# A change to a kernel

A Trainium2 kernel in raw Bass. Each change is traced through the code before it is run; then its result is given, and at the end why.

## The inputs

From the reference program:

~~~python
D_MODEL = 1024
BATCH = 1
SEQ = 256
DEPTH = 1
RMS_EPS = 1e-6
NEG_INF = -1e30
POOL_WIDTH = D_MODEL // 2
POOL_WINDOWS = (2, 4, 8, 16)
POOL_GROUPS = len(POOL_WINDOWS)
POOL_GW = POOL_WIDTH // POOL_GROUPS
RWKV_HEAD_DIM = 64
RWKV_WIDTH = D_MODEL // 2
RWKV_HEADS = RWKV_WIDTH // RWKV_HEAD_DIM
DECAY_LORA = 32
AAA_LORA = 32
GATE_LORA = 96
RWKV_GN_EPS = 64e-5
NSA_HEAD_DIM = 64
NSA_WIDTH = D_MODEL
NSA_HEADS = NSA_WIDTH // NSA_HEAD_DIM
NSA_KV_HEADS = 4
NSA_GROUP = NSA_HEADS // NSA_KV_HEADS
NSA_KV_WIDTH = NSA_KV_HEADS * NSA_HEAD_DIM
N_NSA_BRANCHES = 3
CMP_BLOCK = 32
CMP_STRIDE = 16
CMP_HIDDEN = 256
SLC_BLOCK = 64
N_SELECT = 8
WINDOW = 512
NSA_Q_BLOCK = 64
FORCE_BONUS = 1e3
N_BUCKETS = 32
MAX_EXACT = 16
MAX_DISTANCE = 128
N_BRANCHES = 3
POOL_COLS = POOL_WIDTH
RWKV_COLS = 3 * RWKV_WIDTH + DECAY_LORA + AAA_LORA + GATE_LORA
NSA_COLS = NSA_WIDTH + 2 * N_NSA_BRANCHES * NSA_KV_WIDTH + N_NSA_BRANCHES * NSA_HEADS
N_GROUPS = 4
EXPERTS_PER_GROUP = 8
~~~

The reference program's inputs, by name, type and shape:

~~~text
x: float32 [1, 256, 1024]
rel_bias: float32 [32, 16]
norm_mix: float32 [1, 1024]
w_in: float32 [1, 1024, 4816]
pool_w: float32 [1, 4, 128, 128]
pool_scale: float32 [1, 512]
rw_mu: float32 [1, 1696]
rw_w0: float32 [1, 512]
rw_w_up: float32 [1, 32, 512]
rw_a0: float32 [1, 512]
rw_a_up: float32 [1, 32, 512]
rw_g_up: float32 [1, 96, 512]
rw_k_k: float32 [1, 512]
rw_k_a: float32 [1, 512]
rw_r_k: float32 [1, 8, 64]
rw_gn_w: float32 [1, 512]
rw_gn_b: float32 [1, 512]
cmp_pos_k: float32 [1, 32, 64]
cmp_w1_k: float32 [1, 2048, 256]
cmp_w2_k: float32 [1, 256, 64]
cmp_pos_v: float32 [1, 32, 64]
cmp_w1_v: float32 [1, 2048, 256]
cmp_w2_v: float32 [1, 256, 64]
w_branch: float32 [1, 2048, 1024]
w_merge: float32 [1, 1024, 3072]
b_merge: float32 [1, 3072]
w_out: float32 [1, 1024, 1024]
norm_ffn: float32 [1, 1024]
w_router_grp: float32 [1, 1024, 4]
b_router_grp: float32 [1, 4]
w_router_exp: float32 [1, 1024, 32]
b_router_exp: float32 [1, 32]
w_exp_gate: float32 [1, 32, 1024, 256]
w_exp_up: float32 [1, 32, 1024, 256]
w_exp_down: float32 [1, 32, 256, 1024]
norm_final: float32 [1024]
~~~

## The kernel

This version passes the check below. Parts that the changes do not touch are left out, as marked.

~~~python
import math
from contextlib import ExitStack
import numpy as np
import concourse.bass as bass
from concourse import mybir
F32 = mybir.dt.float32
ALU = mybir.AluOpType
ACT = mybir.ActivationFunctionType
AXX = mybir.AxisListType.X
P = 128
D = 1024
S = 256
NT = S // P
KD = D // P
PW = 512
RW = 512
RH = 8
NH, NG = 16, 4
DH = 64
NCMP, CSTRIDE, CBLOCK = 15, 16, 32
NB = 32
E, EPG, NGRP = 32, 8, 4
DE = 256
CH = 64
# ... lines 25 to 44 left out
GANG = 4
NGANG = E // GANG
CAP = 32
GCH = 12
# ... lines 49 to 65 stand in the diff
        out[name] = (at, at + n)
        at += n
    return out, at
PARAMS, NPARAMS = columns([
    ("g_mix", 8), ("g_ffn", 8), ("mu", 14), ("w0", 4), ("a0", 4), ("k_k", 4), ("k_a", 4), ("r_k", 4),
    ("gn_w", 4), ("gn_b", 4), ("pool_scale", 4), ("b_merge", 24),
# ... lines 72 to 78 stand in the diff
LEAD_CONSTS = CONSTS["flip"][0]
def t5_bucket(dist):
# ... lines 81 to 84 left out
def constants():
    c = np.zeros((P, NCONSTS), np.float32)
    def put(name, a):
        lo, hi = CONSTS[name]
        c[:a.shape[0], lo:hi] = a.reshape(a.shape[0], hi - lo)
    r = np.arange(P)
# ... lines 91 to 103 stand in the diff
                                  np.where(dist < 0, NEG, 0.0)[None]]))
    put("eye64", np.eye(P)[:, :DH] + np.eye(P)[:, DH:])
# ... lines 106 to 112 left out
def build_layer(nc, x, params, consts, front, experts, g_final, out, bias_rows):
    ctx = ExitStack()
    with ctx:
# ... lines 116 to 119 left out
        def like(ap, shape):
            return ap.to_broadcast(shape)
        ring = sb("ring", [P, RING * SLOT])
# ... lines 123 to 127 left out
        rawf = sb("raw", [P, 4 * (S + 1)])
# ... lines 129 to 131 left out
        t2 = sb("t2", [P, 4, S])
        t3 = sb("t3", [P, 4, S])
# ... lines 134 to 140 left out
        def pr(name, rows=P):
            lo, hi = PARAMS[name]
            return par[0:rows, lo:hi]
        def cn(name, rows=P):
            lo, hi = CONSTS[name]
            return con[0:rows, lo:hi]
# ... lines 147 to 153 stand in the diff
        ar = arbk[:, 0:8, :].rearrange("p c t -> p (c t)").rearrange("p (m i j t) -> p m i j t", m=4, i=2, j=2)
        bf = arbk[:, 8:12, :]
        kf = arbk[:, 12:16, :]
        kshift = yT[:, 8:16, :].rearrange("p (b g) t -> p b g t", b=2)
# ... lines 158 to 169 stand in the diff
        ysq = t3[:, 0:2, :].rearrange("p c t -> p (c t)")
# ... lines 171 to 181 left out
        cprob = [xf[:, lo:lo + NH * n].rearrange("p (h n) -> p h n", h=NH)
                 for lo, n in ((1580, 7), (1024, NCMP))]
# ... lines 184 to 190 stand in the diff
        xn = mix[:, 0:8, :].rearrange("p c t -> p (c t)").rearrange("p (i d) -> p i d", i=2)
# ... lines 192 to 211 left out
        def rt(name):
            lo, hi = rt_at[name]
# ... lines 214 to 219 left out
        bank_free = [sem(f"bank_free{b}") for b in range(8)]
# ... lines 221 to 227 stand in the diff
            "tok_ready", "w_ready", "rhs_ready", "xu_ready", "gn_ready", "gsig_ready", "router_exp",
# ... lines 229 to 235 stand in the diff
            "state_ready", "ynorm_ready", "yrw_ready", "gated", "merged_ready", "sum_ready", "router_in",
# ... lines 237 to 245 left out
        plan = {}
        nth = ordinal()
        def hand(name, b):
            assert name not in plan
            plan[name] = (b, nth(b))
# ... lines 251 to 270 left out
        hand("ks", 0)
# ... lines 272 to 287 stand in the diff
                hand(f"rx{i}0", 5), hand(f"rx{i}1", 6)
# ... lines 289 to 313 stand in the diff
        hand("cs0", 2), hand("cs1", 3)
        for step, name, b in zip(RWKV_STEPS, ("kw", "vs", "vw"), (1, 2, 3)):
            hand_early(step), hand_late(step)
            if name == "vw":
                hand("s00", 0), hand("s01", 1)
# ... lines 319 to 326 stand in the diff
            for x in gate_share(s):
                if x % (2 * KD) == 0:
# ... lines 329 to 331 left out
        for n, (g, u) in enumerate(UNITS):
# ... lines 333 to 344 left out
            hand(f"pT{g}{u}", 2)
# ... lines 346 to 365 stand in the diff
        hand("places", 5)
        before_loop = [nth(b) for b in range(8)]
        def full(eng, name):
            b, n = plan[name]
            eng.wait_ge(bank_full[b], n + 1)
            return bank[b]
        def chainer(eng, own):
            count = {}
            def chain(ins, name=None, hold=True):
                name = name or own
                count[name] = count.get(name, 0) + 1
                ins.then_inc(q[name], 1)
                if hold:
                    eng.wait_ge(q[name], count[name])
# ... lines 380 to 383 left out
        def _(sp):
# ... lines 385 to 394 left out
            sp.wait_ge(q["win_row"], 1)
# ... lines 396 to 417 left out
        def _(pe):
            def begin(name):
                b, n = plan[name]
                if n:
                    pe.wait_ge(bank_free[b], n)
                return bank[b]
            def end(ins, name):
                ins.then_inc(bank_full[plan[name][0]], 1)
# ... lines 426 to 548 left out
            def values(name, c):
                w = chunk(c).rearrange("p (k c) -> p k c", k=KD)
                o = begin(name)
                for i in range(NT):
                    for k in range(KD):
                        last = mm(o[:, i * 256:(i + 1) * 256], hT[:, k, i * P:(i + 1) * P], w[:, k, :], k, KD)
# ... lines 555 to 560 stand in the diff
                    if i == 0:
                        pe.wait_ge(q["rwkv_ready"], 1)
# ... lines 563 to 595 stand in the diff
                    pe.wait_ge(q["fc_ready"], n + 1)
                    pe.wait_ge(q["state_zeroed"], 1)
                    if n:
                        pe.wait_ge(q["state_ready"], n)
                    if n < NCH - 1:
                        o = begin(f"st{i}{which}")
                        for h in range(RH):
                            m, p = h // 2, h % 2
                            rows = slice(64 * p, 64 * p + 64)
# ... lines 605 to 607 left out
                elif kind == "finish":
                    pe.wait_ge(q["lora_g_ready"], 1)
                    o = begin(f"gup{i}")
                    for m in range(4):
# ... lines 612 to 651 stand in the diff
                    for m in range(4):
                        for flip in range(2):
                            for product in range(3):
                                for c in range(2):
                                    p = (c + flip) % 2
                                    h = 2 * m + p
                                    rows = slice(64 * c, 64 * c + 64)
                                    hs = slice(h * DH, (h + 1) * DH)
                                    oo = fbank[c][64 * p:64 * p + 64, m * P + (64 if product else 0):][:, 0:DH]
                                    left, right = ((rhs[rows, h, 0, :], btok[rows, hs]),
                                                   (btok[rows, hs], rhs[rows, h, 1, :]),
                                                   (ktok[rows, hs], vrow[rows, hs]))[product]
                                    last = pe.matmul(oo, left, right, start=(product < 2), stop=(product != 1))
                                    if m == 3 and flip == 1 and product == 2:
# ... lines 666 to 671 stand in the diff
                        for m in range(4):
                            last = pe.matmul(yb[64 * c:64 * c + 64, m * DH:(m + 1) * DH],
# ... lines 674 to 677 left out
                elif kind == "finish":
# ... lines 679 to 707 stand in the diff
                for hp in range(2):
# ... lines 709 to 757 left out
            def gate_matmuls(share):
                for x in share:
                    j, m, k = x // (2 * KD), x // KD % 2, x % KD
                    w = chunk(C_GATE + j).rearrange("p (k c) -> p k c", k=KD)
                    o = begin(f"mg{j}") if m == k == 0 else bank[plan[f"mg{j}"][0]]
                    last = mm(o[:, m * S:(m + 1) * S], w[:, k, m * P:(m + 1) * P], hT[:, k, :], k, KD)
                    if m == 1 and k == KD - 1:
                        end(last, f"mg{j}")
                        pe_take()
# ... lines 767 to 769 left out
            for n, (g, u) in enumerate(UNITS):
# ... lines 771 to 793 left out
                if u == 5:
                    end(last, f"o{g}")
# ... lines 796 to 810 stand in the diff
                for b in BRANCHES:
# ... lines 812 to 821 left out
                                      yT[:, (8 if b == 2 else 0) + k0 + k, :], k, nk)
# ... lines 823 to 830 stand in the diff
                for i in tiles:
# ... lines 832 to 845 left out
            def route(n):
                pe.wait_ge(q["hT_ready"], 2 + n + 1)
# ... lines 848 to 935 left out
            def dense_experts():
                with pe.Fori(0, NGANG) as gang:
# ... lines 938 to 940 left out
                    for i in range(NT):
# ... lines 942 to 948 left out
                        for half in range(2):
                            pe.wait_ge(q["hid_ready"], gang * 8 + (4 * i + 2 * half + 2))
                            pe.wait_ge(bank_free[4 + half], gang * 2 + (before_loop[4 + half] + i))
# ... lines 952 to 957 left out
                        for n in range(2):
                            pe.wait_ge(bank_free[6 + n], gang * 2 + (before_loop[6 + n] + i))
# ... lines 960 to 966 left out
                    pe.sem_inc(taken, GCH)
# ... lines 968 to 972 left out
        def _(pool):
            pool.memset(rawf[:, :], 0.0).then_inc(q["raw_zeroed"], 1)
            pool.memset(state[:, 0, :, :], 0.0).then_inc(q["state_zeroed"], 1)
            pool.wait_ge(q["lead_loaded"], 32)
            def inverse_root(n, lo, hi):
                pool.wait_ge(q["rms_in"], n + 1)
                pool.tensor_tensor(stat[:, 8 + lo:8 + hi], stat[:, lo:hi], cn("neghalf")[:, lo:hi], ALU.pow)\
                    .then_inc(q["root_ready"], 1)
            for i in range(NT):
                inverse_root(i, i, i + 1)
# ... lines 983 to 1004 stand in the diff
                    inverse_root((2 + n) * NT + i, i, i + 1)
        @block.scalar
        def _(act):
            def copy(o, i_, scale=1.0):
                return act.activation(o, i_, ACT.Copy, scale=scale)
            def flat(o):
                return o[:, :].rearrange("p (a t) -> p a t", a=2)
            count = {}
            def give(ins, name, job):
                count[name] = count.get(name, 0) + 1
                ins.then_inc(q[name], 1)
                act.wait_ge(q[name], count[name])
                act.sem_inc(bank_free[plan[job][0]], 1)
# ... lines 1018 to 1028 left out
            act.wait_ge(q["raw_zeroed"], 1)
# ... lines 1030 to 1083 left out
            def keys(b, name):
                act.wait_ge(q["keys_zeroed"], 2)
# ... lines 1086 to 1107 left out
            act.wait_ge(q["keys_zeroed"], 4)
            for p in range(2):
                ins = copy(kcb[64 * p:64 * p + 64, p, :], b0[64 * p:64 * p + 64, 0:60])
            give(ins, "cmp_kv_ready", "kcb")
# ... lines 1112 to 1141 stand in the diff
                        give(copy(rhs[:, 4 * n:4 * n + 4, :, :], b0[:, :].rearrange("p (h j v) -> p h j v", h=4, j=2)),
                             "xu_ready", f"xu{i}{n}")
                elif kind == "finish":
                    b0 = full(act, f"yT{i}")
                    for m in range(4):
# ... lines 1147 to 1161 stand in the diff
                nb, w = (4, P) if u < 2 else (2, S)
# ... lines 1163 to 1172 left out
            def gate_tanh(gates):
                for j in gates:
                    b0 = full(act, f"mg{j}")
                    for m in range(2):
                        c = 8 + 8 * (j % 3) + 2 * (j // 3) + m
                        ins = act.activation(gsig[j][:, m, :], b0[:, m * S:(m + 1) * S], ACT.Tanh,
                                             bias=halves[:, c:c + 1], scale=0.5)
                    give(ins, "gsig_ready", f"mg{j}")
# ... lines 1181 to 1211 left out
            act.wait_ge(q["nsa_ready"], NG)
            act.dma_start(tok[:, :, :], x.rearrange("(i p) d -> p i d", p=P)).then_inc(q["x_again"], 16)
            def first_gang(s):
# ... lines 1215 to 1227 stand in the diff
            act.wait_ge(q["gated"], NGATE)
            for s in (4, 5, 11):
                first_gang(s)
            act.wait_ge(q["merged_ready"], 4)
            act.dma_start(gfin, g_final).then_inc(q["gfin_loaded"], 16)
            for i in range(NT):
                act.wait_ge(q["root_ready"], 2 * NT + i + 1)
                copy(xn[:, i, :], tok[:, i, :], scale=stat[:, 8 + i:9 + i]).then_inc(q["xn2_ready"], 1)
# ... lines 1236 to 1241 left out
            def gathered_experts():
                with act.Fori(0, NGANG) as gang:
                    act.wait_ge(q["wsel_turned"], gang + 1)
                    copy(wselT, bank[3][:, 2 * P:4 * P].rearrange("p (i t) -> p i t", i=2)).then_inc(q["wselT_ready"], 1)
# ... lines 1246 to 1248 left out
                    copy(ghidT, bank[3][:, 0:2 * P].rearrange("p (f s) -> p f s", f=2)).then_inc(q["ghidT_ready"], 1)
                    for n in range(2):
                        act.wait_ge(q["downed"], gang * 2 + n + 1)
                        copy(ydown[:, n * 512:(n + 1) * 512], bank[4 + n][:, :]).then_inc(q["ydown_ready"], 1)
# ... lines 1253 to 1269 left out
        def _(dve):
            chain = chainer(dve, "dve_chain")
            def flat(o):
                return o[:, :].rearrange("p (a t) -> p a t", a=2)
            def tt(o, a, b, op):
                return dve.tensor_tensor(o, a, b, op)
            def ts(o, a, s1, s2, op0, op1=None):
# ... lines 1277 to 1281 left out
            def row_roots(src, summed=False, first=False):
                for i in range(NT):
                    total = stat[:, 16 + i:17 + i]
# ... lines 1285 to 1325 left out
            dve.sem_inc(q["raw_used"], 1)
            dve.sem_inc(q["mix_ready"], 1)
# ... lines 1328 to 1354 left out
                dve.sem_inc(q["raw_used"], 1)
# ... lines 1356 to 1369 left out
            for m in range(4):
                for c in range(NCH):
                    cs = slice(c * CH, (c + 1) * CH)
                    chain(dve.tensor_tensor_scan(t2[:, m, cs], cn("ones")[:, 0:CH], t1[:, m, cs], 0.0, ALU.mult, ALU.add),
                          hold=(m == 3 and c == 3))
# ... lines 1375 to 1452 left out
            def logits(g, u):
# ... lines 1454 to 1466 left out
                dve.sem_inc(bank_free[plan[f"s{g}{u}"][0]], 1)
            def gated(g, u):
# ... lines 1469 to 1481 left out
                    chain(tt(sm, sm, gate_t[:, 1, c0 + br:c0 + br + 7:6], ALU.mult))
# ... lines 1483 to 1520 stand in the diff
                        chain(tt(fc[:, c, :, 0, :], bv[:, :, 0, :], like(cn("eye64")[:, None, :], [P, 4, DH]), ALU.add),
                              hold=False)
                        chain(dve.tensor_copy(fc[:, c, :, 1, :], bv[:, :, 1, :]), "fc_ready")
                        dve.sem_inc(bank_free[plan[f"fc{i}{c}"][0]], 1)
                elif kind == "scan":
                    n = 2 * i + which
                    if n < NCH - 1:
# ... lines 1528 to 1531 left out
                        dve.sem_inc(bank_free[plan[f"st{i}{which}"][0]], 1)
# ... lines 1533 to 1535 left out
                elif kind == "finish":
# ... lines 1537 to 1541 left out
                    dve.sem_inc(bank_free[plan[f"gup{i}"][0]], 1)
            def group_norm(i):
                yv = ynorm.rearrange("p (m j v) -> p m j v", m=4, j=2)
                for p in range(2):
                    b0 = full(dve, f"y{i}{p}")
                    chain(dve.tensor_copy(yv[:, :, p, :], b0[:, 0:4 * DH].rearrange("p (m v) -> p m v", m=4)))
                    dve.sem_inc(bank_free[plan[f"y{i}{p}"][0]], 1)
# ... lines 1549 to 1558 left out
                dve.wait_ge(q["root_ready"], roots[0])
# ... lines 1560 to 1567 left out
            for n, (g, u) in enumerate(UNITS):
# ... lines 1569 to 1574 left out
                    gated(*UNITS[n + 1])
# ... lines 1576 to 1583 stand in the diff
                    b0 = full(dve, f"mb{n}{b}")
                    o = macc if at == 0 else mtmp
                    chain(stt(o, gsig[3 * n + b], 1.0, flat(b0), ALU.add, ALU.mult), "gated")
                    dve.sem_inc(bank_free[plan[f"mb{n}{b}"][0]], 1)
# ... lines 1588 to 1592 left out
            def sum_turned(n):
# ... lines 1594 to 1596 left out
                dve.sem_inc(bank_free[plan[f"hT2{n}"][0]], 1)
            for n in range(4):
# ... lines 1599 to 1601 left out
                dve.sem_inc(bank_free[plan[f"out{n}"][0]], 1)
# ... lines 1603 to 1611 left out
            for i in range(NT):
                dve.wait_ge(q["root_ready"], roots[0] - NT + 1 + i)
# ... lines 1614 to 1652 left out
            at = place[:, :, 0:E]
# ... lines 1654 to 1658 left out
            def seat(gang):
                slots = like(cn("falling")[:, None, 0:CAP], [P, GANG, CAP])
# ... lines 1661 to 1737 left out
def kernel(**inputs):
# ... lines 1739 to 1744 left out
    def put(name, v):
        lo, hi = PARAMS[name]
# ... lines 1747 to 1774 left out
    for c0, at, n in ((C_K, r0 + RW, 2), (C_R, r0, 2), (C_V, r0 + 2 * RW, 2), (C_KC, n0 + 1024, 1), (C_VC, n0 + 1280, 1),
                      (C_Q[0], n0, 2), (C_Q[2], n0 + 512, 2), (C_KS, n0 + 1536, 1), (C_KW, n0 + 2048, 1), (C_VS, n0 + 1792, 1),
                      (C_VW, n0 + 2304, 1), (C_POOL, 0, 2)):
# ... lines 1778 to 1803 left out
    rows = nc.dram_tensor("bias_rows", (NH, 384), F32, kind="Internal").ap()
# ... lines 1805 to 1807 left out
~~~

## The check

Each version is built for the chip and then run in the instruction-level simulator with its race detector on. The run must end, and the outputs must be finite and agree with the reference within bounds. A version can fail by a data race, a semaphore race, a deadlock, NaN or inf, wrong values, a read of memory that it has not written, or a refusal by the build. The simulator fills memory that was never written with NaN and refuses most reads of bytes that still belong to an earlier tile.

## Change 1, to the kernel above

~~~diff
--- before.py
+++ after.py
@@ -49,17 +49,16 @@
 RWKV_STEPS = []
 for _i in range(NT):
     RWKV_STEPS += [("turn", _i, 0)] + ([("finish", _i - 1, 0)] if _i else [])
-    RWKV_STEPS += [("products", _i, _half) for _half in range(2)]
-    for _grp in range(2):
-        RWKV_STEPS += [("seed", _i, (_grp, 0))] + [("level", _i, (_grp, _n)) for _n in range(5)]
+    RWKV_STEPS += [("products", _i, 0), ("seed", _i, 0)] + [("level", _i, _n) for _n in range(5)]
     RWKV_STEPS += [("solve", _i, 0), ("local", _i, 0), ("scan", _i, 0), ("scan", _i, 1)]
 RWKV_STEPS += [("finish", NT - 1, 0)]
 BRANCHES = (2, 0, 1)
 UNITS = [(_g, _u) for _g in range(NG) for _u in range(6)]
 BEFORE = 4
 DURING = BEFORE + NG + len(UNITS)
-NGATE, NEARLY = 12, 4
-LAST = len(RWKV_STEPS) - 1
+NGATE, NEARLY = 12, 8
+RWKV_STEPS += [None] * (DURING - len(RWKV_STEPS))
+assert len(RWKV_STEPS) == DURING
 def columns(parts):
     at, out = 0, {}
     for name, n in parts:
@@ -72,7 +71,7 @@
     ("lora_up", RW), ("g_up", RW), ("pool_w", PW), ("w2_k", 2 * DH), ("w2_v", 2 * DH),
     ("pos_k", 16), ("pos_v", 16), ("rel", NH), ("b_router", NGRP + E)])
 CONSTS, NCONSTS = columns([
-    ("ident", P), ("neghalf", 8), ("flip", P), ("headsum", P), ("intra", 4 * P), ("level", 6 * P),
+    ("ident", P), ("neghalf", 8), ("flip", P), ("headsum", P), ("intra", 4 * CH), ("level", 6 * CH),
     ("onehot", 384), ("eye64", DH), ("count", 4 * 16), ("ones", P), ("earlier", P),
     ("falling", E)])
 LEAD_PARAMS = PARAMS["lora_up"][0]
@@ -91,13 +90,12 @@
     put("ident", np.eye(P))
     put("flip", np.eye(P)[::-1])
     put("headsum", (r[:, None] // DH == r[None, :] // DH) * 1.0)
-    same = r[:, None] // CH == r[None, :] // CH
-    before, upto = same & (r[:, None] < r[None, :]), same & (r[:, None] <= r[None, :])
+    sc, tc = (r % CH)[:, None], np.arange(CH)[None, :]
+    before, upto = sc < tc, sc <= tc
     put("intra", np.concatenate([before, upto, before, upto], 1) * 1.0)
     level = []
     for n in (1, 2, 4, 8, 16, 32):
-        level.append((r[:, None] // (2 * n) == r[None, :] // (2 * n))
-                     & (r[:, None] % (2 * n) < n) & (r[None, :] % (2 * n) >= n))
+        level.append((sc // (2 * n) == tc // (2 * n)) & (sc % (2 * n) < n) & (tc % (2 * n) >= n))
     put("level", np.concatenate(level, 1) * 1.0)
     dist = 255 - np.arange(384)
     put("onehot", np.concatenate([(np.arange(NB)[:, None] == t5_bucket(dist)[None, :]) * 1.0,
@@ -147,7 +145,7 @@
         ident = cn("ident")
         spare = ring[:, FRING * SLOT:RING * SLOT]
         bias = spare[:, 0:4096].rearrange("p (h m) -> p h m", h=NH)
-        amat = spare[:, 4096:8192].rearrange("p (h j t) -> p h j t", h=RH, j=4)
+        amat = spare[:, 4096:6144].rearrange("p (h j t) -> p h j t", h=RH, j=4)
         qT = spare[:, 8192:10240].rearrange("p (m t) -> p m t", m=8)
         kT = spare[:, 10240:14336].rearrange("p (q b g t) -> p q b g t", q=2, b=2, g=NG)
         window = arbk[:, :, :]
@@ -158,12 +156,12 @@
         btok = t1[:, 0:2, :].rearrange("p c t -> p (c t)")
         ktok = t1[:, 2:4, :].rearrange("p c t -> p (c t)")
         vrow = t2[:, 0:2, :].rearrange("p c t -> p (c t)")
-        lmask = t2[:, 2:4, :].rearrange("p c t -> p (c t)").rearrange("p (h t) -> p h t", h=4)
-        xinv = t3[:, 0:2, :].rearrange("p c t -> p (c t)").rearrange("p (h t) -> p h t", h=4)
-        zinv = [rawf[:, g * 512:(g + 1) * 512].rearrange("p (h t) -> p h t", h=4) for g in range(2)]
-        winv = t3[:, 2:4, :].rearrange("p c t -> p (c t)").rearrange("p (h t) -> p h t", h=4)
+        lmask = [t2[:, 2:4, :].rearrange("p c t -> p (c t)").rearrange("p (h t) -> p h t", h=RH),
+                 rawf[:, 512:1024].rearrange("p (h t) -> p h t", h=RH)]
+        xinv = t3[:, 0:2, :].rearrange("p c t -> p (c t)").rearrange("p (h t) -> p h t", h=RH)
+        zinv = rawf[:, 0:512].rearrange("p (h t) -> p h t", h=RH)
+        winv = t3[:, 2:4, :].rearrange("p c t -> p (c t)").rearrange("p (h t) -> p h t", h=RH)
         rhs = mix[:, 0:4, :].rearrange("p c t -> p (c t)").rearrange("p (h j v) -> p h j v", h=RH, j=2)
-        padded = t3[:, :, :].rearrange("p c t -> p (c t)").rearrange("p (m q n) -> p m q n", m=2, q=2)
         bonus = mix[:, 4:8, :]
         fc = t3[:, :, :].rearrange("p c t -> p (c t)").rearrange("p (c m j v) -> p c m j v", c=2, m=4, j=2)
         ynorm = t2[:, 2:4, :].rearrange("p c t -> p (c t)")
@@ -184,7 +182,7 @@
         cprobT = xf[0:NCMP, 0:1024].rearrange("p (i h t) -> p i h t", i=2, h=4)
         astat = small[:, 64:128]
         gsig = [spare[:, lo:lo + 512].rearrange("p (m t) -> p m t", m=2)
-                for lo in list(range(14336, 14336 + 512 * NEARLY, 512)) + list(range(0, 4096, 512))]
+                for lo in list(range(14336, 16384, 512)) + list(range(6144, 8192, 512)) + list(range(0, 2048, 512))]
         merged = arbk[:, 0:8, :]
         macc = t2[:, 0:2, :]
         mtmp = t2[:, 2:4, :]
@@ -221,7 +219,7 @@
         names = [
             "lead_loaded", "small_loaded", "x_loaded0", "x_loaded1", "x_again", "stored", "gfin_loaded",
             "win_stored", "win_ready",
-            "raw_zeroed", "keys_zeroed", "padded_zeroed", "padded_ready", "root_ready", "lmask_ready", "state_zeroed",
+            "raw_zeroed", "keys_zeroed", "root_ready", "lmask_ready", "state_zeroed",
             "raw_ready", "gate_tanh", "lora_w_ready", "lora_g_tanh", "kshift_ready", "bias_ready", "q_ready",
             "k_ready", "v_ready", "u_ready", "gx_ready", "gelu_tanh", "decay_tanh", "rate_tanh", "kk_root",
             "hidT_ready", "cmp_kv_ready", "decay_exp", "cexp_ready", "cprobT_ready", "exp_ready", "probT_ready",
@@ -229,7 +227,7 @@
             "silu_tanh", "hidT2_ready", "gtanh_ready", "wselT_ready", "ghidT_ready",
             "ydown_ready",
             "gathered", "wsel_turned", "gate_up", "hid_turned", "downed", "scattered",
-            "halves_ready", "rms_in", "xn_ready", "hT_ready", "hT_odd_ready", "xn2_ready", "raw_used", "mix_ready", "win_row", "gates_ready",
+            "halves_ready", "rms_in", "xn_ready", "hT_ready", "hT_odd_ready", "y_local", "xn2_ready", "raw_used", "mix_ready", "win_row", "gates_ready",
             "xcmp_ready", "pool_ready", "kk_sq_ready", "kk_max", "gelu_in", "gelu_ready", "log_ready",
             "lora_g_ready", "pool_out", "bonus_ready", "rwkv_ready", "cexp_in", "cprob_ready", "exp_in",
             "prob_ready", "nsa_ready", "amat_ready", "z_ready", "x_ready", "rx_ready", "fc_ready",
@@ -272,16 +270,17 @@
         hand("kcb", 7), hand("vcb", 6)
         hand("bonus0", 4), hand("bonus1", 5)
         def hand_early(step):
+            if step is None:
+                return
             kind, i, which = step
             if kind == "turn":
                 hand(f"tok{i}0", 5), hand(f"tok{i}1", 6)
             elif kind == "finish":
                 hand(f"gup{i}", 6)
             elif kind == "products":
-                for h in range(4 * which, 4 * which + 2):
-                    hand(f"A{i}{h}", 5 + h % 3)
+                hand(f"A{i}00", 5), hand(f"A{i}01", 6)
             elif kind == "level":
-                hand("W%d%d%d" % (i, *which), 5)
+                hand(f"W{i}{which}", 5)
             elif kind == "solve":
                 hand(f"w0{i}", 5)
             elif kind == "local":
@@ -289,25 +288,28 @@
             elif kind == "scan" and 2 * i + which < NCH - 1:
                 hand(f"st{i}{which}", 5)
         def hand_late(step):
+            if step is None:
+                return
             kind, i, which = step
             if kind == "turn":
                 hand(f"tok{i}2", 7), hand(f"atok{i}", 5)
             elif kind == "finish":
                 hand(f"yT{i}", 5)
             elif kind == "products":
-                for h in range(4 * which + 2, 4 * which + 4):
-                    hand(f"A{i}{h}", 5 + h % 3)
+                hand(f"A{i}10", 7), hand(f"A{i}11", 5)
             elif kind == "seed":
-                hand("XZ%d%d" % (i, which[0]), 6)
+                hand(f"XZ{i}", 6)
             elif kind == "level":
-                if which[1] < 4:
-                    hand("X%d%d%d" % (i, *which), 6)
-                hand("Z%d%d%d" % (i, *which), 7)
+                if which < 4:
+                    hand(f"X{i}{which}", 6)
+                hand(f"Z{i}{which}", 7)
             elif kind == "solve":
                 hand(f"xu{i}0", 6), hand(f"xu{i}1", 7)
             elif kind == "local":
                 hand(f"fc{i}0", 5), hand(f"fc{i}1", 7)
         def hand_after(step):
+            if step is None:
+                return
             kind, i, which = step
             if kind == "local":
                 hand(f"y{i}0", 6), hand(f"y{i}1", 7)
@@ -319,8 +321,10 @@
             hand(name, b)
         hand_early(RWKV_STEPS[3]), hand_late(RWKV_STEPS[3])
         def gate_share(s):
-            total, slots = NEARLY * 2 * KD, DURING - BEFORE
-            return range(total * s // slots, total * (s + 1) // slots)
+            slots = DURING - BEFORE
+            j = s * NEARLY // slots
+            lo, hi = -(-slots * j // NEARLY), -(-slots * (j + 1) // NEARLY)
+            return range(2 * KD * j + 2 * KD * (s - lo) // (hi - lo), 2 * KD * j + 2 * KD * (s + 1 - lo) // (hi - lo))
         def gates_done(s):
             return [x // (2 * KD) for x in gate_share(s) if x % (2 * KD) == 2 * KD - 1] if s >= 0 else []
         def hand_gates(s):
@@ -346,20 +350,11 @@
             hand_late(step)
             hand_gates(next(slot))
             hand_after(step)
-        beside = {NEARLY + j: step for j, step in enumerate(RWKV_STEPS[DURING:LAST])}
-        beside[NGATE - 1] = RWKV_STEPS[LAST]
         for j in range(NEARLY, NGATE):
-            if j in beside:
-                hand_early(beside[j])
             hand(f"mg{j}", j % 4)
-            if j in beside and j < NGATE - 1:
-                hand_late(beside[j])
-                hand_after(beside[j])
         for n in range(4):
             for at, b in enumerate(BRANCHES):
                 hand(f"mb{n}{b}", (3 * n + at) % 4)
-                if n == at == 0:
-                    hand_late(beside[NGATE - 1])
         hand("out0", 6), hand("out1", 7), hand("hT20", 0)
         hand("out2", 6), hand("hT21", 1), hand("router", 4)
         hand("out3", 7), hand("hT22", 2), hand("hT23", 3)
@@ -555,6 +550,8 @@
                 end(last, name)
                 pe_take()
             def early(step):
+                if step is None:
+                    return
                 kind, i, which = step
                 ts = slice(i * P, (i + 1) * P)
                 if kind == "turn":
@@ -563,33 +560,27 @@
                     for w_, src in enumerate((bf, kf)):
                         turned(f"tok{i}{w_}", [src[:, m, ts] for m in range(4)])
                 elif kind == "products":
-                    products(i, range(4 * which, 4 * which + 2))
+                    products(i, 0)
                 elif kind == "level":
-                    grp, n = which
-                    turn_ = 2 * i + grp
-                    pe.wait_ge(q["x_ready"], 5 * turn_ + n + 1)
-                    pe.wait_ge(q["lmask_ready"], 6 * turn_ + n + 2)
-                    o = begin(f"W{i}{grp}{n}")
-                    for h in range(4):
-                        last = pe.matmul(o[:, h * P:(h + 1) * P], lmask[:, h, :], xinv[:, h, :], start=True, stop=True)
-                    end(last, f"W{i}{grp}{n}")
+                    n = which
+                    pe.wait_ge(q["x_ready"], 5 * i + n + 1)
+                    pe.wait_ge(q["lmask_ready"], 6 * i + n + 2)
+                    chunkwise(f"W{i}{n}", lmask[(n + 1) % 2], xinv)
                 elif kind == "solve":
-                    pe.wait_ge(q["z_ready"], 12 * (i + 1))
+                    pe.wait_ge(q["z_ready"], 6 * (i + 1))
                     pe.wait_ge(q["tok_ready"], 4 * (i + 1))
-                    o = begin(f"w0{i}")
-                    for h in range(RH):
-                        last = pe.matmul(o[:, h * DH:(h + 1) * DH], amat[:, h, 2, :], vrow[:, h * DH:(h + 1) * DH],
-                                         start=True, stop=True)
-                    end(last, f"w0{i}")
+                    chunkwise(f"w0{i}", amat[:, :, 2, :], vrow.rearrange("p (h v) -> p h v", h=RH))
                 elif kind == "local":
                     pe.wait_ge(q["xu_ready"], 2 * (i + 1))
-                    for n in range(2):
-                        o = begin(f"rx{i}{n}")
-                        for hh in range(4):
-                            h = 4 * n + hh
-                            last = pe.matmul(o[64 * (h % 2):64 * (h % 2) + 64, (hh // 2) * P:(hh // 2 + 1) * P],
-                                             rhs[:, h, 0, :], amat[:, h, 1, :], start=True, stop=True)
-                        end(last, f"rx{i}{n}")
+                    rbank = [begin(f"rx{i}{c}") for c in range(2)]
+                    for h in range(RH):
+                        m, p = h // 2, h % 2
+                        for c in range(2):
+                            rows = slice(64 * c, 64 * c + 64)
+                            last = pe.matmul(rbank[c][64 * p:64 * p + 64, m * CH:(m + 1) * CH],
+                                             rhs[rows, h, 0, :], amat[rows, h, 1, :], start=True, stop=True)
+                            if h == RH - 1:
+                                end(last, f"rx{i}{c}")
                 elif kind == "scan":
                     n = 2 * i + which
                     pe.wait_ge(q["rx_ready"], 2 * (i + 1))
@@ -612,40 +603,43 @@
                         last = pe.matmul(o[:, m * P:(m + 1) * P], pr("g_up", 96)[:, m * P:(m + 1) * P], mix[0:96, 13, ts],
                                          start=True, stop=True)
                     end(last, f"gup{i}")
+            def chunkwise(name, left, right):
+                o = begin(name)
+                for h in range(RH):
+                    for c in range(2):
+                        rows = slice(64 * c, 64 * c + 64)
+                        last = pe.matmul(o[rows, h * CH:(h + 1) * CH], left[rows, h, :], right[rows, h, :],
+                                         start=True, stop=True)
+                end(last, name)
             def late(step):
+                if step is None:
+                    return
                 kind, i, which = step
                 ts = slice(i * P, (i + 1) * P)
                 if kind == "turn":
                     turned(f"tok{i}2", [mix[:, 8 + m, ts] for m in range(4)])
                     turned(f"atok{i}", [ar[:, m, i, 0, :] for m in range(4)])
                 elif kind == "products":
-                    products(i, range(4 * which + 2, 4 * which + 4))
+                    products(i, 1)
                 elif kind == "seed":
-                    grp = which[0]
-                    pe.wait_ge(q["z_ready"], 6 * (2 * i + grp) + 1)
-                    turned(f"XZ{i}{grp}", [zinv[grp][:, h, :] for h in range(4)])
+                    pe.wait_ge(q["lmask_ready"], 6 * i + 1)
+                    chunkwise(f"XZ{i}", lmask[0], like(cn("eye64")[:, None, :], [P, RH, CH]))
                 elif kind == "level":
-                    grp, n = which
-                    turn_ = 2 * i + grp
-                    z = zinv[grp]
-                    pe.wait_ge(q["w_ready"], 5 * turn_ + n + 1)
-                    pe.wait_ge(q["z_ready"], 6 * turn_ + n + 1)
+                    n = which
+                    pe.wait_ge(q["w_ready"], 5 * i + n + 1)
+                    pe.wait_ge(q["z_ready"], 6 * i + n + 1)
                     if n < 4:
-                        o = begin(f"X{i}{grp}{n}")
-                        for h in range(4):
-                            last = pe.matmul(o[:, h * P:(h + 1) * P], z[:, h, :], winv[:, h, :], start=True, stop=True)
-                        end(last, f"X{i}{grp}{n}")
-                    o = begin(f"Z{i}{grp}{n}")
-                    for h in range(4):
-                        last = pe.matmul(o[:, h * P:(h + 1) * P], winv[:, h, :], z[:, h, :], start=True, stop=True)
-                    end(last, f"Z{i}{grp}{n}")
+                        chunkwise(f"X{i}{n}", zinv, winv)
+                    chunkwise(f"Z{i}{n}", winv, zinv)
                 elif kind == "solve":
                     pe.wait_ge(q["rhs_ready"], i + 1)
                     for n in range(2):
                         o = begin(f"xu{i}{n}")
                         for h in range(4):
-                            last = pe.matmul(o[:, h * P:(h + 1) * P], zinv[n][:, h, :], rhs[:, 4 * n + h, :, :],
-                                             start=True, stop=True)
+                            for c in range(2):
+                                rows = slice(64 * c, 64 * c + 64)
+                                last = pe.matmul(o[rows, h * P:(h + 1) * P], zinv[rows, 4 * n + h, :],
+                                                 rhs[rows, 4 * n + h, :, :], start=True, stop=True)
                         end(last, f"xu{i}{n}")
                 elif kind == "local":
                     fbank = [begin(f"fc{i}{c}") for c in range(2)]
@@ -666,6 +660,7 @@
                                         end(last, f"fc{i}{c}")
                 elif kind == "scan":
                     c = which
+                    pe.wait_ge(q["y_local"], i + 1)
                     for p in range(2):
                         rows = slice(64 * p, 64 * p + 64)
                         yb = bank[plan[f"y{i}{p}"][0]]
@@ -679,29 +674,42 @@
                     pe.wait_ge(q["ynorm_ready"], i + 1)
                     turned(f"yT{i}", [ynorm[:, m * P:(m + 1) * P] for m in range(4)])
             def after(step):
+                if step is None:
+                    return
                 kind, i, _ = step
                 if kind == "local":
                     ybank = [begin(f"y{i}{p}") for p in range(2)]
                     for h in range(RH):
                         m, p = h // 2, h % 2
-                        oo = ybank[p][:, m * DH:(m + 1) * DH]
-                        pe.matmul(oo, amat[:, h, 1, :], rhs[:, h, 1, :], start=(m == 0), stop=False, skip_group_check=True)
-                        pe.matmul(oo, amat[:, h, 3, :], vrow[:, h * DH:(h + 1) * DH], start=False, stop=False,
-                                  skip_group_check=True)
+                        for c in range(2):
+                            rows = slice(64 * c, 64 * c + 64)
+                            pe.matmul(ybank[p][rows, m * DH:(m + 1) * DH], amat[rows, h, 1, :], rhs[rows, h, 1, :],
+                                      start=(m == 0), stop=False, skip_group_check=True)
+                        for c in range(2):
+                            rows = slice(64 * c, 64 * c + 64)
+                            last = pe.matmul(ybank[p][rows, m * DH:(m + 1) * DH], amat[rows, h, 3, :],
+                                             vrow[rows, h * DH:(h + 1) * DH], start=False, stop=False,
+                                             skip_group_check=True)
+                    last.then_inc(q["y_local"], 1)
             def turned(name, parts):
                 o = begin(name)
                 for b, part in enumerate(parts):
                     last = pe.transpose(o[:, b * P:(b + 1) * P], part, ident)
                 end(last, name)
-            def products(i, heads):
-                pe.wait_ge(q["padded_ready"], 2 * i + heads[0] // 4 + 1)
-                for h in heads:
-                    m, p = h // 2, h % 2
-                    o = begin(f"A{i}{h}")
+            def products(i, pair):
+                obank = [begin(f"A{i}{pair}{p}") for p in range(2)]
+                for mm_ in range(2):
+                    m = 2 * pair + mm_
                     for j, left in enumerate((bf, kf)):
-                        last = pe.matmul(o[:, j * S:(j + 1) * S], left[:, m, i * P:(i + 1) * P], padded[:, m % 2, p, :],
-                                         start=True, stop=True)
-                    end(last, f"A{i}{h}")
+                        for c in range(2):
+                            ts = slice(i * P + 64 * c, i * P + 64 * c + 64)
+                            for p in range(2):
+                                rows = slice(64 * p, 64 * p + 64)
+                                last = pe.matmul(obank[p][64 * c:64 * c + 64, mm_ * 256 + j * P:mm_ * 256 + (j + 1) * P],
+                                                 left[rows, m, ts], ar[rows, m, i, :, 64 * c:64 * c + 64],
+                                                 start=True, stop=True)
+                                if mm_ == j == c == 1:
+                                    end(last, f"A{i}{pair}{p}")
             def scores(g, u):
                 p = u % 2
                 o = begin(f"s{g}{u}")
@@ -796,15 +804,7 @@
                 gate_matmuls(gate_share(next(slot)))
                 after(step)
             for j in range(NEARLY, NGATE):
-                x = 2 * KD * j
-                if j in beside:
-                    early(beside[j])
-                gate_matmuls(range(x, x + KD))
-                if j < NGATE - 1 and j in beside:
-                    late(beside[j])
-                gate_matmuls(range(x + KD, x + 2 * KD))
-                if j in beside:
-                    after(beside[j])
+                gate_matmuls(range(2 * KD * j, 2 * KD * (j + 1)))
             pe.wait_ge(q["pool_out"], 2)
             pe.wait_ge(q["nsa_ready"], NG)
             for n in range(4):
@@ -823,8 +823,6 @@
                     end(last, f"mb{n}{b}")
                     if b:
                         pe_take()
-                    if n == 0 and b == 2:
-                        late(beside[NGATE - 1])
             def output(n, tiles):
                 w = chunk(C_OUT + n).rearrange("p (k c) -> p k c", k=KD)
                 o = begin(f"out{n}") if 0 in tiles else bank[plan[f"out{n}"][0]]
@@ -983,22 +981,15 @@
             pool.wait_ge(q["small_loaded"], 32)
             level = cn("level").rearrange("p (n t) -> p n t", n=6)
             for i in range(NT):
-                pool.wait_ge(*((q["rwkv_ready"], 1) if i == 0 else (q["ynorm_ready"], i)))
-                pool.memset(t3[:, :, :], 0.0).then_inc(q["padded_zeroed"], 1)
-                for grp in range(2):
-                    turn_ = 2 * i + grp
-                    for n in range(6):
-                        if n == 0:
-                            pool.wait_ge(q["amat_ready"], 8 * i + 8)
-                            if grp:
-                                full(pool, f"W{i}{grp - 1}4")
-                        elif n == 1:
-                            pool.wait_ge(q["z_ready"], 6 * turn_ + 1)
-                        else:
-                            full(pool, f"W{i}{grp}{n - 2}")
-                        pool.tensor_tensor(lmask, amat[:, 4 * grp:4 * grp + 4, 0, :],
-                                           like(level[:, n:n + 1, :], [P, 4, P]), ALU.mult)\
-                            .then_inc(q["lmask_ready"], 1)
+                pool.wait_ge(q["amat_ready"], 4 * (i + 1))
+                for n in range(6):
+                    if n == 2:
+                        pool.wait_ge(q["z_ready"], 6 * i + 1)
+                        full(pool, f"XZ{i}")
+                    elif n > 2:
+                        full(pool, f"W{i}{n - 3}")
+                    pool.tensor_tensor(lmask[n % 2], amat[:, :, 0, :], like(level[:, n:n + 1, :], [P, RH, CH]), ALU.mult)\
+                        .then_inc(q["lmask_ready"], 1)
                 inverse_root(NT + i, 0, RH)
             for n in range(2):
                 for i in range(NT):
@@ -1112,30 +1103,29 @@
             b0 = full(act, "vcb")
             give(copy(vcb, b0[0:NCMP, 0:256].rearrange("p (g v) -> p g v", g=NG)), "cmp_kv_ready", "vcb")
             def early(step):
+                if step is None:
+                    return
                 kind, i, which = step
                 if kind == "turn":
                     for w_, dst in enumerate((btok, ktok)):
                         b0 = full(act, f"tok{i}{w_}")
                         give(copy(dst, b0[:, :]), "tok_ready", f"tok{i}{w_}")
                 elif kind == "level":
-                    name = "W%d%d%d" % (i, *which)
+                    name = f"W{i}{which}"
                     b0 = full(act, name)
-                    give(copy(winv, b0[:, :].rearrange("p (h t) -> p h t", h=4)), "w_ready", name)
+                    give(copy(winv, b0[:, :].rearrange("p (h t) -> p h t", h=RH)), "w_ready", name)
                 elif kind == "solve":
                     b0 = full(act, f"w0{i}")
                     give(copy(rhs[:, :, 1, :], b0[:, :].rearrange("p (h v) -> p h v", h=RH)), "rhs_ready", f"w0{i}")
             def late(step):
+                if step is None:
+                    return
                 kind, i, which = step
                 if kind == "turn":
                     b0 = full(act, f"tok{i}2")
                     give(copy(vrow, b0[:, :]), "tok_ready", f"tok{i}2")
                     b0 = full(act, f"atok{i}")
                     give(copy(rhs[:, :, 0, :], b0[:, :].rearrange("p (h v) -> p h v", h=RH)), "tok_ready", f"atok{i}")
-                    if i == 0:
-                        pad(0, 0)
-                elif kind == "products" and which == 0:
-                    full(act, f"A{i}3")
-                    pad(i, 1)
                 elif kind == "solve":
                     for n in range(2):
                         b0 = full(act, f"xu{i}{n}")
@@ -1147,15 +1137,6 @@
                         ins = act.activation(yT[:, 4 + m, i * P:(i + 1) * P], b0[:, m * P:(m + 1) * P], ACT.Identity,
                                              bias=pr("gn_b")[:, m:m + 1], scale=pr("gn_w")[:, m:m + 1])
                     give(ins, "gn_ready", f"yT{i}")
-                    if i + 1 < NT:
-                        pad(i + 1, 0)
-            def pad(i, which):
-                act.wait_ge(q["padded_zeroed"], i + 1)
-                for m in range(2):
-                    for p in range(2):
-                        rows = slice(64 * p, 64 * p + 64)
-                        ins = copy(padded[rows, m, p, :], ar[rows, 2 * which + m, i, :, :].rearrange("p j t -> p (j t)"))
-                ins.then_inc(q["padded_ready"], 1)
             def exps(g, u):
                 n = 6 * g + u
                 act.wait_ge(q["exp_in"], n + 1)
@@ -1215,13 +1196,7 @@
                 act.dma_start(ring[:, s * SLOT:(s + 1) * SLOT], experts[0, s]).then_inc(loaded[s], 16)
             for s in (8, 9, 10):
                 first_gang(s)
-            for j in range(NEARLY, NGATE):
-                if j in beside:
-                    early(beside[j])
-                    if j < NGATE - 1:
-                        late(beside[j])
-                gate_tanh([j])
-            late(beside[NGATE - 1])
+            gate_tanh(range(NEARLY, NGATE))
             act.wait_ge(q["yrw_ready"], NT)
             first_gang(6)
             first_gang(7)
@@ -1483,38 +1458,42 @@
                 pv = prob[:, n % 2, :].rearrange("p (b k) -> p b k", b=nb)
                 chain(tt(pv, pv, like(sm[:, :, None], [P, nb, w]), ALU.mult), "prob_ready", hold=False)
             def rwkv(step):
+                if step is None:
+                    return
                 kind, i, which = step
                 if kind == "products":
-                    for h in range(4 * which, 4 * which + 4):
-                        b0 = full(dve, f"A{i}{h}")
-                        chain(tt(amat[:, h, :, :].rearrange("p j t -> p (j t)"), b0[:, :], cn("intra"), ALU.mult),
-                              "amat_ready")
-                        dve.sem_inc(bank_free[plan[f"A{i}{h}"][0]], 1)
+                    by_parity = amat.rearrange("p (m q) j t -> p m q (j t)", q=2)
+                    for pair in range(2):
+                        for p in range(2):
+                            b0 = full(dve, f"A{i}{pair}{p}")
+                            chain(tt(by_parity[:, 2 * pair:2 * pair + 2, p, :], flat(b0),
+                                     like(cn("intra")[:, None, :], [P, 2, 4 * CH]), ALU.mult), "amat_ready")
+                            dve.sem_inc(bank_free[plan[f"A{i}{pair}{p}"][0]], 1)
                 elif kind == "seed":
-                    grp = which[0]
-                    dve.wait_ge(q["lmask_ready"], 6 * (2 * i + grp) + 1)
-                    chain(tt(zinv[grp], lmask, like(ident[:, None, :], [P, 4, P]), ALU.add), "z_ready")
-                    b0 = full(dve, f"XZ{i}{grp}")
-                    chain(dve.tensor_copy(xinv, b0[:, :].rearrange("p (h t) -> p h t", h=4)), "x_ready")
-                    dve.sem_inc(bank_free[plan[f"XZ{i}{grp}"][0]], 1)
+                    eyes = like(cn("eye64")[:, None, :], [P, RH, CH])
+                    dve.wait_ge(q["lmask_ready"], 6 * i + 1)
+                    chain(tt(zinv, lmask[0], eyes, ALU.add), "z_ready", hold=False)
+                    b0 = full(dve, f"XZ{i}")
+                    chain(tt(xinv, b0[:, :].rearrange("p (h t) -> p h t", h=RH), eyes, ALU.add), "x_ready")
+                    dve.wait_ge(q["z_ready"], chain.count["z_ready"])
+                    dve.sem_inc(bank_free[plan[f"XZ{i}"][0]], 1)
                 elif kind == "level":
-                    grp, n = which
-                    z = zinv[grp]
+                    n = which
                     if n < 4:
-                        b0 = full(dve, f"X{i}{grp}{n}")
-                        chain(tt(xinv, xinv, b0[:, :].rearrange("p (h t) -> p h t", h=4), ALU.add), "x_ready", hold=False)
-                    b0 = full(dve, f"Z{i}{grp}{n}")
-                    chain(tt(z, z, b0[:, :].rearrange("p (h t) -> p h t", h=4), ALU.add), "z_ready")
+                        b0 = full(dve, f"X{i}{n}")
+                        chain(tt(xinv, xinv, b0[:, :].rearrange("p (h t) -> p h t", h=RH), ALU.add), "x_ready", hold=False)
+                    b0 = full(dve, f"Z{i}{n}")
+                    chain(tt(zinv, zinv, b0[:, :].rearrange("p (h t) -> p h t", h=RH), ALU.add), "z_ready")
                     if n < 4:
                         dve.wait_ge(q["x_ready"], chain.count["x_ready"])
-                        dve.sem_inc(bank_free[plan[f"X{i}{grp}{n}"][0]], 1)
-                    dve.sem_inc(bank_free[plan[f"Z{i}{grp}{n}"][0]], 1)
+                        dve.sem_inc(bank_free[plan[f"X{i}{n}"][0]], 1)
+                    dve.sem_inc(bank_free[plan[f"Z{i}{n}"][0]], 1)
                 elif kind == "local":
-                    for n in range(2):
-                        b0 = full(dve, f"rx{i}{n}")
-                        rv = ar[:, 2 * n:2 * n + 2, i, 1, :]
-                        chain(tt(rv, rv, b0[:, 0:2 * P].rearrange("p (m t) -> p m t", m=2), ALU.add), "rx_ready")
-                        dve.sem_inc(bank_free[plan[f"rx{i}{n}"][0]], 1)
+                    for c in range(2):
+                        b0 = full(dve, f"rx{i}{c}")
+                        rv = ar[:, :, i, 1, 64 * c:64 * c + 64]
+                        chain(tt(rv, rv, b0[:, 0:4 * CH].rearrange("p (m t) -> p m t", m=4), ALU.add), "rx_ready")
+                        dve.sem_inc(bank_free[plan[f"rx{i}{c}"][0]], 1)
                     for c in range(2):
                         b0 = full(dve, f"fc{i}{c}")
                         bv = b0[:, :].rearrange("p (m j v) -> p m j v", m=4, j=2)
@@ -1576,8 +1555,6 @@
                 if n + 2 < len(UNITS):
                     logits(*UNITS[n + 2])
             attended(NG - 1)
-            for j in sorted(beside):
-                rwkv(beside[j])
             for n in range(4):
                 dve.wait_ge(q["gsig_ready"], 3 * n + 3)
                 for at, b in enumerate(BRANCHES):
~~~

### Trace

1. Hunks in order.
- Step list: `products` and `seed`/`level` lose their group index; NEARLY 4 to 8; `None` padding up to DURING.
- CONSTS and `constants()`: `intra` becomes 4*CH and `level` 6*CH, with masks per 64-chunk.
- Views: `amat` shrinks to spare 4096:6144; two `lmask` buffers (t2 half, rawf 512:1024); `zinv` in rawf 0:512; `padded` gone.
- `gsig` offsets move.
- Semaphores: `padded_*` removed, `y_local` added.
- Bank plan: names A, W, X, Z, XZ on banks 5 to 7; new `gate_share`; `beside` gone.
- PE: 64x64 chunkwise matmuls. Pool: mask loop, memset of t3 removed. ACT: `pad` removed, late gates in one `gate_tanh`. DVE: products, seed, level, local reshaped.

2. Step list. For i=0: turn, products, seed, 5 levels, solve, local, 2 scans = 12. For i=1 the same plus finish = 13. The last finish makes 26. DURING = 4+4+24 = 32, so 6 `None` are added and the assert holds. Every dispatcher printed returns on `None`.

3. `gate_share`: slots = 28, NEARLY = 8. Boundaries ceil(3.5j) = 0,4,7,11,14,18,21,25,28. s=0 gives range(0,4); s=3 gives 12..16; s=4 gives 16..21; s=6 ends at 32; s=27 ends at 128. Each gate starts exactly at a slot start and ends in slot hi-1. Under the old formula gate 0 ended at s=6 (13..16) and gate 1 began at s=7, so the end-then-begin spacing over slots is the same. The bank that `hand_gates` gives is left out.

4. Products layout. Is the right (j,t) written for each head? `obank[p]` at column mm_*256 + j*128 receives `ar[rows, m, i, :, 64c:64c+64]`, N = 2*64. Thus 256 columns per head = 4 x 64, and a bank holds two heads = 512 fp32. DVE writes `by_parity[:, 2*pair:2*pair+2, p, :]`, that is h = 2m+p. `intra` is broadcast from [P,256]. The shapes agree.

5. Row tiles and PSUM. The Trainium skill's PSUM page says that two TensorE writes from different row tiles of one tiling mode into one bank x quadrant, with no synchronization between them, collide. In products, row tile p goes to `obank[p]`: separate banks. In rx, row tile c goes to `rbank[c]`. In `chunkwise` and xu, row tile c writes partitions 64c..64c+63 of one bank: quadrants 0,1 against 2,3, disjoint. In the y banks, local uses row tile c on rows 64c, while scan uses row tile p on rows 64c; for p != c those meet in one quadrant. `pe.wait_ge(q["y_local"], i + 1)` with `last.then_inc(q["y_local"], 1)` closes that, since matmuls complete in program order.

6. Accumulation in y. `start=(m == 0)` runs for both c; each clears only its own two quadrants of the bank. Columns for m=1..3 then find clear bits and overwrite, and `amat 3` adds on top. The second c does not touch the first's quadrants. This is sound.

7. Inverse. The seed computes lmask[0]^T times eye64, whose 64-row halves are identities, and DVE adds the eyes: xinv = (I+L)^T. Level n reads `lmask[(n + 1) % 2]` after lmask_ready 6i+n+2. Pool writes n=2 into lmask[0] after z_ready 6i+1 and full XZ, its two readers. n=3 goes into lmask[1] after full W0, which read lmask[1]; n=4 after W1; n=5 after W2. For i=0 the writes n=0,1 need amat_ready 4, and DVE makes 4 increments. For i=1, amat_ready 8 follows products that PE ran after W04 and after yT0 read `ynorm`. Counts: z 6, x 5, w 5 per tile, matching the waits.

8. Removed memset and `pad`. Does xinv overwrite fc while scans read it? For i=1, DVE writes xinv after full XZ1, and PE issues that after scan(0,*); PE completes in order. winv follows W, so it is later still. `rwkv_ready` stays awaited in the first turn.

9. `gsig` move. New list: j=0..3 at spare 14336..16384, j=4..7 at 6144..8192, j=8..11 at 0..2048. Does this meet `amat`? It ends at 6144, so no. `bias` occupies 0:4096, but j=8..11 are written after `nsa_ready`.

10. Does anything else write spare 6144..8192? `first_gang(s)` issues `act.dma_start(ring[:, s * SLOT:(s + 1) * SLOT], experts[0, s])`. SLOT and FRING are on left-out lines, but a chunk is `p (k c)` with KD=8 and 256 columns = 2048. Slots 8,9,10 are loaded after `nsa_ready`; with SLOT=2048 and FRING=4 they are spare 8192:14336, exactly qT and kT. Slots 4,5,11, held back until `gated`, are spare 0:4096 and 14336:16384, exactly the old gsig. Slots 6,7 are 4096:8192, exactly the old amat, released by `yrw_ready`. All three groups agree with GCH=12.

11. Slot 7 is therefore spare 6144:8192, now gsig[4..7]. ACT after the change runs `gate_tanh(range(NEARLY, NGATE))`, `act.wait_ge(q["yrw_ready"], NT)`, `first_gang(6)`, `first_gang(7)`, and only then `act.wait_ge(q["gated"], NGATE)`. Does `yrw_ready` follow the reads of gsig[4..7]? It belongs to the RWKV branch, whose last finish is step 25 of 32. The reads are in DVE's merge, after `attended(NG - 1)`: `stt(o, gsig[3 * n + b], 1.0, flat(b0), ALU.add, ALU.mult)`. n=1 with b=2,0,1 reads gsig 5,3,4; n=2 reads 8,6,7. Those operations raise `gated`, which ACT has not awaited at `first_gang(7)`.

12. Can another wait order them? DVE waits `gsig_ready` 3n+3 and the mb banks; neither depends on the DMA. The DMA depends on nothing from DVE beyond `yrw_ready` and `nsa_ready`. Thus the 16 DMA engines write expert weights into the same bytes that DVE reads for n=1 and n=2, with no semaphore between. The wait that guards slots 4, 5 and 11 does not cover 7. Slot 6 holds the new amat, finished by `yrw_ready`, so it is safe; slot 5 is now merely held longer than needed.

13. Weighing. The chunked arithmetic, bank order and mask buffers close. The unordered pair DMA slot 7 against DVE reads of gsig[4..7] exists on every schedule. Wrong values could follow, if weights replace gates, but the race detector meets the pair first. No earlier fault is seen in the printed lines. The forecast is a data race.

Verdict before the run: it fails with a data race (chance of passing: 4 in 100).

### Result

The version failed with a data race.

~~~text
RaceCondition: Single-core race (core 0)
READ(ring) without proper synchronization with prior op WRITE(ring) that updates slot_loaded7 to 16, but this READ only waited on slot_loaded7 >= 0. The prior op is SDMA packets on HWDGE queue of Activation (qActDynamicHW) engines 0,1,2,3,4,5,6,7,8,9,10,11,12,13,14,15 (#5 on engine 0).
Prior Instruction I-3810 : ACT DMACopy out=[dt.float32@ring_set+14336:[[24576, 128], [1, 2048]]] in=[dt.float32@experts_set+1835008:[[2048, 128], [1, 2048]]] queue=qActDynamicHW mode=Copy oob_is_err=True cce_op=AluOpType.bypass single_packet=False ant_dge_precooked=True  update:S[slot_loaded7]+=16
Current Instruction I-4782 : DVE TensorScalarPtr wait:S[bank_full3]>=14 out=[dt.float32@t2_set:[[1024, 128], [1, 512]]] in=[dt.float32@ring_set+14848:[[24576, 128], [1, 512]], 1, dt.float32@bank3_set:[[512, 128], [1, 512]]] op0=AluOpType.add reverse0=False op1=AluOpType.mult reverse1=False apply_transpose=False is_tensor_scalar_addr=False is_scalar_tensor_tensor=True is_tensor_tensor_scan=False negate_second_output=False  update:S[gated]++1
~~~

## Trying a fix

Steps 11 and 12 found this. DMA I-3810 writes ring column 14336, slot 7; I-4782 reads column 14848, gsig[5], and increments `gated`. Slot 7 must therefore wait for `gated`, beside slots 4, 5 and 11. Slot 6 holds only `amat` and may stay.

~~~diff
--- before.py
+++ after.py
@@ -1200,7 +1200,6 @@
             act.wait_ge(q["yrw_ready"], NT)
             first_gang(6)
-            first_gang(7)
             act.wait_ge(q["gated"], NGATE)
-            for s in (4, 5, 11):
+            for s in (4, 5, 7, 11):
                 first_gang(s)
             act.wait_ge(q["merged_ready"], 4)
~~~

All twelve merge operations increment `gated`, so `act.wait_ge(q["gated"], NGATE)` places the load of slot 7 after every read of gsig[4..7]. Those operations need gates and merge banks, not expert weights, so the later load should close no cycle of waits. Each slot is still loaded once, with its own semaphore. What remains is a later fault hidden by this race, in left-out lines; the run had already reached the merge, so that is unlikely. Chance of passing: 89 in 100.

The patched version passed the check.

The pass confirms that the load of slot 7 was the fault and that its wait on `gated` closes no cycle of waits; the patched version was not run on a chip. The patch cures the fault and keeps the whole change. It gives up the overlap of slot 7's load with the merge. Slot 5 no longer holds gates, so by the code its load could move ahead of `gated`.

## Why change 1 failed

The rule that decides the case stands on the Trainium skill's page "Trainium Architecture — The Big Picture": the engines run in parallel, each with its own instruction stream, and synchronize only through semaphores. A DMA engine waits on no semaphore, so ACT, which issues the load of slot 7, has to wait for DVE's reads before it issues it. Before change 1, slot 7 held the upper half of `amat`, finished by `yrw_ready`; gsig[4..11] lay in slots 4 and 5, loaded only after `gated`.

A chip would be exposed too, since by the code no semaphore separates the read and the load. Expert weights could replace the gates (not run).

The trace in hindsight. The forecast was right, with the right cause. Steps 11 and 12 decided it. Step 11's order 5, 3, 4 makes gsig[5] the first exposed read, the one reported.

Step 3's "the end-then-begin spacing over slots is the same" holds for the one slot from a gate's last share to the next gate's first; it leaves out that the old gates began 7 slots apart and the new ones begin 4 or 3 apart.

Step 10 inferred SLOT=2048 and FRING=4, whose definitions are left out. The message settles SLOT (slot 7 at 14336; row 24576 = 12 x 2048), and 14848 fits FRING=4. The patched version's pass supports, in the simulator, what steps 4 to 8 found of the chunked inverse, the mask buffers and the PSUM banks.

To carry over. When a change moves a buffer inside memory that later DMAs refill slot by slot, recompute which slot each piece falls in. Check that the wait before that slot's load covers the last use of everything the slot now holds, not only of what it held before.
